# A change to a kernel

A Trainium2 kernel in Tile. Each change is traced through the code before it is run; then its result is given, and at the end why.

## The inputs

From the reference program:

~~~python
D_MODEL = 1024
BATCH = 1
SEQ = 1024
DEPTH = 1
N_META = 16
GLA_HEADS = 4
GLA_DK = D_MODEL // 2
GLA_DV = D_MODEL
GLA_DKH = GLA_DK // GLA_HEADS
GLA_DVH = GLA_DV // GLA_HEADS
GLA_RANK = 16
GATE_TAU = 16.0
CHUNK = 64
META_PAD = CHUNK - N_META
CONF_CH = D_MODEL
CONF_K = 31
D_FF = 2816
FFN_K = 3
IN_WIDTHS = (GLA_DK, GLA_DK, GLA_DV, GLA_DV, GLA_RANK, 2 * CONF_CH, D_MODEL, D_MODEL)
N_IN = sum(IN_WIDTHS)
RMS_EPS = 1e-6
LN_EPS = 1e-5
kernel_name = "gla_conformer_gated_hybrid_block"
_drawn_inputs = setup_inputs
def setup_inputs(seed: int = 0) -> dict:
    key = jax.random.key(seed)
    ks = jax.random.split(key, 24)
    nrm = lambda k, shape, s: jax.random.normal(k, shape, jnp.float32) * s
    return {
        "x": nrm(ks[0], (BATCH, SEQ, D_MODEL), 1.0),
        "meta_tokens": nrm(ks[1], (N_META, D_MODEL), 1.0),
        "norm_mix_g": 1.0 + nrm(ks[2], (DEPTH, D_MODEL), 0.02),
        "w_in": nrm(ks[3], (DEPTH, D_MODEL, N_IN), D_MODEL ** -0.5),
        "w_alpha_up": nrm(ks[4], (DEPTH, GLA_RANK, GLA_DK), GLA_RANK ** -0.5),
        "b_alpha": nrm(ks[5], (DEPTH, GLA_DK), 0.1),
        "gla_norm_g": 1.0 + nrm(ks[6], (DEPTH, GLA_DV), 0.02),
        "w_gla_o": nrm(ks[7], (DEPTH, GLA_DV, D_MODEL), GLA_DV ** -0.5),
        "conf_dw_w": nrm(ks[8], (DEPTH, CONF_K, CONF_CH), CONF_K ** -0.5),
        "conf_dw_b": nrm(ks[9], (DEPTH, CONF_CH), 0.02),
        "conf_ln_g": 1.0 + nrm(ks[10], (DEPTH, CONF_CH), 0.02),
        "conf_ln_b": nrm(ks[11], (DEPTH, CONF_CH), 0.02),
        "w_conf_o": nrm(ks[12], (DEPTH, CONF_CH, D_MODEL), CONF_CH ** -0.5),
        "w_out": nrm(ks[13], (DEPTH, D_MODEL, D_MODEL), D_MODEL ** -0.5),
        "norm_ffn_g": 1.0 + nrm(ks[14], (DEPTH, D_MODEL), 0.02),
        "w_up": nrm(ks[15], (DEPTH, D_MODEL, 2 * D_FF), D_MODEL ** -0.5),
        "ffn_dw_w": nrm(ks[16], (DEPTH, FFN_K, D_FF), FFN_K ** -0.5),
        "ffn_dw_b": nrm(ks[17], (DEPTH, D_FF), 0.02),
        "w_down": nrm(ks[18], (DEPTH, D_FF, D_MODEL), D_FF ** -0.5),
        "final_norm_g": 1.0 + nrm(ks[19], (D_MODEL,), 0.02),
    }
def setup_inputs(seed=0):
    import zlib
    import numpy as np
    out = dict(_drawn_inputs(seed))
    spreads = {}
    factors = {'norm_mix_g': 3.497,
     'b_alpha': 3.729,
     'gla_norm_g': 8.0,
     'conf_dw_b': 19.407,
     'conf_ln_g': 59.064,
     'conf_ln_b': 64.0,
     'norm_ffn_g': 12.124,
     'ffn_dw_b': 16.78,
     'final_norm_g': 8.046}
    for name, (base, spread) in spreads.items():
        noise = np.random.default_rng([zlib.crc32(name.encode()), seed]).standard_normal(out[name].shape)
        drawn = base * np.exp(spread * noise) if base else spread * noise
        out[name] = __import__('jax').numpy.asarray(drawn.astype(out[name].dtype))
    for name, factor in factors.items():
        out[name] = (out[name] * factor).astype(out[name].dtype)
    return out
~~~

## The kernel

This version passes the check below.

~~~python
from collections import deque
from contextlib import ExitStack
import numpy as np
import concourse.bass as bass
import concourse.tile as tile
from concourse import mybir
from concourse.masks import make_identity
F32 = mybir.dt.float32
F32R = mybir.dt.float32r
U8 = mybir.dt.uint8
AF = mybir.ActivationFunctionType
ALU = mybir.AluOpType
P = 128
D = 1024
KT = D // P
SEQ = 1024
META = 16
L = SEQ + META
T0 = META - 2
LQ = L - T0
HEADS = 4
DVH = 256
CH = 128
NCH = SEQ // CH
TAU = 16.0
CONV_K = 31
DFF = 2816
FT = DFF // P
G = 2
RMS_EPS = 1e-6
LN_EPS = 1e-5
SLOT = 1056
CHUNKS_S = [(0, 256), (256, 392), (648, 392)]
CHUNKS_L = [(0, 348), (348, 346), (694, 346)]
HT = 516
QT = HT // 2
CHUNKS_H = [(0, QT), (QT, QT), (HT, QT), (HT + QT, LQ - HT - QT)]
CHUNKS_Q = [(0, 342), (342, 342), (684, 342)]
BANDS = [64, 32, 16]
FINE = [8, 4, 2, 1]
PV = {}
_o = 0
for _n, _w in [("mix_g", KT), ("b_alpha", HEADS), ("gla_g", KT), ("dw_w", KT * CONV_K), ("dw_b", KT),
               ("ln_g", KT), ("ln_b", KT), ("ffn_g", KT), ("fdw_w", FT * 3), ("fdw_b", FT), ("fin_g", KT)]:
    PV[_n] = _o
    _o += _w
NPV = _o
def level_masks():
    m = np.zeros((P, len(FINE), CH), np.float32)
    j, i = np.arange(P)[:, None], np.arange(P)[None, :]
    for n, s in enumerate(FINE):
        m[:, n] = (j // (2 * s) == i // (2 * s)) & (j % (2 * s) < s) & (i % (2 * s) >= s)
    return m.reshape(P, -1)
def build(ctx, tc, xT, w_mix, w_o3, w_up, w_dn, w_au, pvec, masks, outT):
    nc = tc.nc
    V, S, PO, PE = nc.vector, nc.scalar, nc.gpsimd, nc.tensor
    cst = ctx.enter_context(tc.tile_pool(name="cst", bufs=1))
    slots = ctx.enter_context(tc.tile_pool(name="slots", bufs=35))
    wraw = ctx.enter_context(tc.tile_pool(name="wraw", bufs=2))
    wspl = ctx.enter_context(tc.tile_pool(name="wspl", bufs=3))
    sm = ctx.enter_context(tc.tile_pool(name="sm", bufs=2))
    uid = [0]
    banks = {}
    def open_banks(**pools):
        if "stack" in banks:
            banks["stack"].close()
        banks["stack"] = ExitStack()
        for name, (bufs, width) in pools.items():
            uid[0] += 1
            pool = tc.tile_pool(name=f"{name}_{uid[0]}", bufs=bufs, space=bass.MemoryType.PSUM)
            banks[name] = (banks["stack"].enter_context(pool), width)
    dr = ctx.enter_context(tc.tile_pool(name="dr", bufs=1, space=bass.MemoryType.DRAM))
    def slot(dt=F32, nm="s"):
        uid[0] += 1
        return slots.tile([P, SLOT], dt, tag="slot", name=f"{nm}_{uid[0]}")
    def bank(name):
        uid[0] += 1
        pool, width = banks[name]
        return pool.tile([P, width], F32, tag=name, name=f"{name}_{uid[0]}")
    def psum():
        return bank("mm")
    def psumg():
        return bank("g")
    open_banks(mm=(4, 512), g=(4, 512))
    def small(shape, tag, dt=F32, bufs=None):
        uid[0] += 1
        return sm.tile(shape, dt, tag=tag, name=f"{tag}_{uid[0]}", bufs=bufs)
    def tmp512():
        return small([P, 520], "t512", bufs=6)
    pv = cst.tile([P, NPV], F32, name="pv")
    ones = cst.tile([P, P], F32, name="ones")
    V.memset(ones, 1.0 / D)
    ident = cst.tile([P, P], F32, name="ident")
    make_identity(nc, ident)
    msk = cst.tile([P, len(FINE) * CH], U8, name="msk")
    Pt = cst.tile([P, SEQ], F32, name="Pt")
    PO.memset(Pt, 0.0)
    wau = cst.tile([P, 512], F32R, name="wau")
    nhalf = cst.tile([P, 16], F32, name="nhalf")
    V.memset(nhalf, -0.5)
    nba = cst.tile([P, HEADS], F32, name="nba")
    def pcol(name, i):
        return pv[:, PV[name] + i : PV[name] + i + 1]
    epsr = cst.tile([P, 1], F32, name="epsr")
    V.memset(epsr, RMS_EPS)
    epsl = cst.tile([P, 1], F32, name="epsl")
    V.memset(epsl, LN_EPS)
    def exp_ln_tables():
        tc.keep_in_program_order(S.preload_act_table_set("natural_log_exp_and_others"))
    def load_alpha(src):
        with tc.high_priority(offset=4000):
            raw = wraw.tile([P, 1024], F32, tag="raw", name="wr_a")
            hl = wspl.tile([P, 1024], F32R, tag="hi", name="wh_a")
            nc.sync.dma_start(raw, src)
            S.activation(hl, raw, AF.Copy)
            lo, full = (t.rearrange("p (k n) -> p k n", n=P)[:, :, 96:112] for t in (hl, raw))
            V.tensor_tensor(lo, full, lo.bitcast(F32), op=ALU.subtract)
        return hl, None
    def load_raw(src):
        uid[0] += 1
        raw = wraw.tile([P, 1024], F32, tag="raw", name=f"wr_{uid[0]}")[:, : src.shape[-1]]
        nc.sync.dma_start(raw, src)
        return raw
    def split_w(raw, eng=None):
        uid[0] += 1
        n = raw.shape[-1]
        hi = wspl.tile([P, 1024], F32R, tag="hi", name=f"wh_{uid[0]}")[:, :n]
        lo = wspl.tile([P, 1024], F32R, tag="lo", name=f"wl_{uid[0]}")[:, :n]
        S.activation(hi, raw, AF.Copy)
        (eng or V).tensor_tensor(lo, raw, hi.bitcast(F32), op=ALU.subtract)
        return hi, lo
    def load_w(src, eng=None):
        with tc.high_priority(offset=4000):
            return split_w(load_raw(src), eng)
    def mm3(out, whi, wlo, pairs, cols, first=True, last=True):
        n = len(pairs)
        c0, c1 = cols
        if wlo is None:
            for k, (wk, (hi, lo)) in enumerate(pairs):
                PE.matmul(out, whi[:, wk], hi[:, c0:c1], start=k == 0, stop=False)
                PE.matmul(out, whi[:, wk], lo[:, c0:c1], start=False, stop=k == n - 1)
            return
        for k, (wk, (hi, lo)) in enumerate(pairs):
            PE.matmul(out, whi[:, wk], hi[:, c0:c1], start=first and k == 0, stop=False)
            PE.matmul(out, whi[:, wk], lo[:, c0:c1], start=False, stop=False)
            PE.matmul(out, wlo[:, wk], hi[:, c0:c1], start=False, stop=last and k == n - 1)
    def operand(t, n=2 * HT, eng=None):
        hi, lo = slot(F32R, "oph"), slot(F32R, "opl")
        split(t[:, :n], hi[:, :n], lo[:, :n], eng)
        return hi, lo
    def block(w, act, chunks, off, evac):
        whi, wlo = w
        pairs = [(slice(k * P, (k + 1) * P), act[k]) for k in range(KT)]
        for c0, n in chunks:
            pt = psum()
            mm3(pt[:, :n], whi, wlo, pairs, (off + c0, off + c0 + n))
            evac(pt[:, :n], c0, n)
            tick()
    def blocks_by_chunk(items, act):
        ws = [next_w() for _ in items]
        for c in range(len(items[0][0])):
            for (whi, wlo), (chunks, off, evac) in zip(ws, items):
                c0, n = chunks[c]
                pairs = [(slice(k * P, (k + 1) * P), act[k]) for k in range(KT)]
                pt = psum()
                mm3(pt[:, :n], whi, wlo, pairs, (off + c0, off + c0 + n))
                evac(pt[:, :n], c0, n)
    def split(src, hi, lo, eng=None):
        S.activation(hi, src, AF.Copy)
        (eng or V).tensor_tensor(lo, src, hi.bitcast(F32), op=ALU.subtract)
    def rsqrt_from(pt, out, n, eps, tmp):
        ms, a, _ = tmp
        V.tensor_scalar(ms, pt, eps, None, op0=ALU.add)
        S.activation(a, ms, AF.Ln)
        S.activation(a, a, AF.Exp, scale=-0.5)
        V.tensor_tensor(out, a, a, op=ALU.mult)
        V.scalar_tensor_tensor(out, out, -0.5, ms, op0=ALU.mult, op1=ALU.mult)
        V.scalar_tensor_tensor(out, out, 1.5, a, op0=ALU.add, op1=ALU.mult)
    def chunk_tmps(n):
        return [tmp512()[:, :n] for i in range(2)] + [None]
    conv_q, gla_q, ln_q = deque(), deque(), deque()
    rate = {"conv": 0.0, "gla": 0.0, "ln": 0.0, "conv_due": 0.0, "gla_due": 0.0, "ln_due": 0.0}
    def step(q):
        while q:
            if next(q[0], None) is not None:
                return
            q.popleft()
    def tick():
        for name, q in (("gla", gla_q), ("conv", conv_q), ("ln", ln_q)):
            rate[name + "_due"] = min(rate[name + "_due"] + rate[name], 64.0) if q else 0.0
            while rate[name + "_due"] >= 1.0 and q:
                step(q)
                rate[name + "_due"] -= 1.0
    def drain(q):
        while q:
            step(q)
    exp_ln_tables()
    xs = [slot(nm="x") for _ in range(KT)]
    u = [(slot(F32R, "uh"), slot(F32R, "ul")) for _ in range(KT)]
    for ci, (c0, n) in enumerate(CHUNKS_S):
        with tc.high_priority(offset=0 if ci else 20000):
            for k in range(KT):
                nc.sync.dma_start(xs[k][:, c0 : c0 + n], xT[k, :, c0 : c0 + n])
        if ci == 0:
            nc.scalar.dma_start(pv, pvec)
    wraw_a = slot(nm="wau")
    nc.scalar.dma_start(wraw_a[:, :512], w_au)
    S.activation(wau, wraw_a[:, :512], AF.Copy)
    V.tensor_tensor(wau[64:80, :], wraw_a[64:80, :512], wau[64:80, :].bitcast(F32), op=ALU.subtract)
    mraw = slot(nm="mraw")
    nc.scalar.dma_start(mraw[:, : len(FINE) * CH], masks)
    V.tensor_copy(msk, mraw[:, : len(FINE) * CH])
    V.tensor_scalar(nba, pv[:, PV["b_alpha"] : PV["b_alpha"] + HEADS], -1.0, None, op0=ALU.mult)
    for c0, n in CHUNKS_S:
        pt = psumg()
        for k in range(0, KT, 2):
            xa, xb = (xs[k + e][:, c0 : c0 + n] for e in range(2))
            sa, sb = tmp512(), tmp512()
            S.activation(sa[:, :n], xa, AF.Square)
            V.tensor_tensor(sb[:, :n], xb, xb, op=ALU.mult)
            V.tensor_tensor(sa[:, :n], sa[:, :n], sb[:, :n], op=ALU.add)
            PE.matmul(pt[:, :n], ones, sa[:, :n], start=(k == 0), stop=(k == KT - 2))
        rs = tmp512()
        rsqrt_from(pt[:, :n], rs[:, :n], n, RMS_EPS, chunk_tmps(n))
        for k in range(KT):
            xc = xs[k][:, c0 : c0 + n]
            V.scalar_tensor_tensor(xc, xc, pcol("mix_g", k), rs[:, :n], op0=ALU.mult, op1=ALU.mult)
            split(xc, u[k][0][:, c0 : c0 + n], u[k][1][:, c0 : c0 + n], PO if k % 2 else V)
    NB_A, NB_Q, NB_K, NB_V, NB_R, NB_C1, NB_C2, NB_G, NB_H = 0, 1, 5, 9, 17, 25, 33, 41, 49
    order = [NB_A]
    for h in range(HEADS):
        order += [NB_Q + h, NB_K + h, NB_V + 2 * h, NB_V + 2 * h + 1]
        for i in (2 * h, 2 * h + 1):
            order += [NB_C2 + i, NB_C1 + i]
        if h:
            order += [NB_R + 2 * h - 2, NB_R + 2 * h - 1]
    order += [NB_G + i for i in range(8)] + [NB_R + 6, NB_R + 7] + [NB_H + i for i in range(8)]
    seq = [w_mix[i] for i in order]
    w_alpha = seq[0]
    seq += [w_o3[i] for i in range(16)]
    seq += [w_o3[16 + i] for _ in range(2) for i in range(8)]
    wq = deque()
    wpos = [0]
    def next_w(ahead=1):
        while wpos[0] < len(seq) and len(wq) < ahead + 1:
            src = seq[wpos[0]]
            wq.append(load_alpha(src) if src is w_alpha else load_w(src, PO if wpos[0] < 51 else V))
            wpos[0] += 1
        return wq.popleft()
    y_d = [dr.tile([P, LQ], F32, name=f"y_d{i}") for i in range(KT)]
    og_d = [dr.tile([P, LQ], F32, name=f"og_d{i}") for i in range(KT)]
    gg_d = [dr.tile([P, LQ], F32, name=f"gg_d{i}") for i in range(KT)]
    gc_d = [dr.tile([P, LQ], F32, name=f"gc_d{i}") for i in range(KT)]
    a_sb = slot(F32R, "a")
    def ev_a(pt, c0, n):
        sl = slice(c0, c0 + n)
        S.activation(a_sb[:, sl], pt, AF.Copy)
        V.tensor_tensor(a_sb[32:48, sl], pt[32:48], a_sb[32:48, sl].bitcast(F32), op=ALU.subtract)
    def copy_ev(dst, scale=1.0):
        return lambda pt, c0, n: S.activation(dst[:, c0 : c0 + n], pt, AF.Copy, scale=scale)
    q, k = slot(nm="q"), slot(nm="k")
    blocks_by_chunk([(CHUNKS_S, 0, ev_a), ([(max(a - T0, 0), n - (0 if a else T0)) for a, n in CHUNKS_S], T0,
                                           copy_ev(q, float(P) ** -0.5)), (CHUNKS_S, 0, copy_ev(k))], u)
    def log_alpha(h):
        r = slot(nm="r")
        l = slot(nm="l")
        nb = slot(nm="nb")
        for c0, n in CHUNKS_L:
            pt = psumg()
            PE.matmul(pt[:, :n], wau[:, h * P : (h + 1) * P], a_sb[:, c0 : c0 + n], start=True, stop=True)
            S.activation(r[:, c0 : c0 + n], pt[:, :n], AF.Relu, bias=nba[:, h : h + 1], scale=-1.0)
            S.activation(l[:, c0 : c0 + n], pt[:, :n], AF.Abs, bias=pcol("b_alpha", h))
        S.activation(l[:, :L], l[:, :L], AF.Exp, scale=-1.0)
        S.activation(l[:, :L], l[:, :L], AF.Ln, bias=1.0)
        for c0, n in [(0, META)] + [(META + i * CH, CH) for i in range(NCH)]:
            V.tensor_tensor_scan(nb[:, c0 : c0 + n], r[:, c0 : c0 + n], l[:, c0 : c0 + n], initial=0.0,
                                 op0=ALU.add, op1=ALU.add)
        return nb
    ysum = slot(nm="ysum")
    def conv(i, c):
        y = slot(nm="y")
        V.tensor_scalar(y[:, :LQ], c[:, 0:LQ], pcol("dw_w", i * CONV_K), pcol("dw_b", i), op0=ALU.mult, op1=ALU.add)
        yield 1
        for j in range(1, CONV_K):
            V.scalar_tensor_tensor(y[:, :LQ], c[:, j : j + LQ], pcol("dw_w", i * CONV_K + j), y[:, :LQ],
                                   op0=ALU.mult, op1=ALU.add)
            yield 1
        nc.sync.dma_start(y_d[i], y[:, :LQ])
        if i == 0:
            PO.tensor_copy(ysum[:, :LQ], y[:, :LQ])
        else:
            PO.tensor_tensor(ysum[:, :LQ], ysum[:, :LQ], y[:, :LQ], op=ALU.add)
        yield 1
    def c_pair(i):
        sg = slot(nm="sg")
        c = slot(nm="c")
        PO.memset(c[:, 0:META], 0.0)
        block(next_w(), u, CHUNKS_L, 0,
              lambda pt, c0, n: S.activation(sg[:, c0 : c0 + n], pt, AF.Sigmoid))
        block(next_w(), u, CHUNKS_L, 0,
              lambda pt, c0, n: V.tensor_tensor(c[:, META + c0 : META + c0 + n], pt, sg[:, c0 : c0 + n], op=ALU.mult))
        conv_q.append(conv(i, c))
    def gla(h, q, k, vt):
        nb = log_alpha(h)
        yield 1
        kx = k[:, META : META + SEQ]
        qx = q[:, 1 : 1 + SEQ]
        nx = nb[:, META : META + SEQ]
        np_ = nb[:, META - 1 : META - 1 + SEQ]
        vtok = [slot(nm="vt"), slot(nm="vt")]
        vmeta = small([16, DVH], "vmeta", bufs=1)
        pt = psumg()
        for d in range(2):
            PE.transpose(pt[:16, d * P : (d + 1) * P], vt[d][:, :META], ident)
        S.activation(vmeta, pt[:16, :DVH], AF.Copy)
        for c2 in range(4):
            pt = psumg()
            for e in range(2):
                for d in range(2):
                    t0 = META + (2 * c2 + e) * CH
                    PE.transpose(pt[:, e * DVH + d * P : e * DVH + (d + 1) * P], vt[d][:, t0 : t0 + CH], ident)
            S.activation(vtok[c2 // 2][:, (c2 % 2) * 512 : (c2 % 2) * 512 + 512], pt, AF.Copy)
            yield 1
        def vc(c):
            return vtok[c // 4][:, (c % 4) * DVH : (c % 4 + 1) * DVH]
        nx3 = nx.rearrange("p (c t) -> p c t", t=CH)
        dec = small([P, NCH], "dec")
        S.activation(dec, nx3[:, :, CH - 1 : CH].rearrange("p c t -> p (c t)"), AF.Exp, scale=-1.0 / TAU)
        kd = slot(nm="kd")
        kd3 = kd[:, :SEQ].rearrange("p (c t) -> p c t", t=CH)
        V.tensor_tensor(kd3, nx3[:, :, CH - 1 : CH].broadcast_to([P, NCH, CH]), nx3, op=ALU.subtract)
        S.activation(kd[:, :SEQ], kd[:, :SEQ], AF.Exp, scale=-1.0 / TAU)
        V.tensor_tensor(kd[:, :SEQ], kd[:, :SEQ], kx, op=ALU.mult)
        qd = slot(nm="qd")
        S.activation(qd[:, :SEQ], np_, AF.Exp, scale=-1.0 / TAU)
        V.memset(qd[:, :SEQ].rearrange("p (c t) -> p c t", t=CH)[:, :, 0:1], 1.0)
        V.tensor_tensor(qd[:, :SEQ], qd[:, :SEQ], qx, op=ALU.mult)
        yield 1
        km = small([P, 32], "km")
        V.tensor_tensor(km[:, 0:16], nb[:, 15:16].broadcast_to([P, 16]), nb[:, 0:16], op=ALU.subtract)
        V.tensor_tensor(km[:, 16:31], nb[:, 14:15].broadcast_to([P, 15]), nb[:, 0:15], op=ALU.subtract)
        S.activation(km[:, 0:31], km[:, 0:31], AF.Exp, scale=-1.0 / TAU)
        V.tensor_tensor(km[:, 0:16], km[:, 0:16], k[:, 0:16], op=ALU.mult)
        V.tensor_tensor(km[:, 16:31], km[:, 16:31], k[:, 0:15], op=ALU.mult)
        pm = psumg()
        PE.matmul(pm[:15, 0:1], km[:, 16:31], q[:, 0:1], start=True, stop=True)
        PE.transpose(pm[:16, P : 2 * P], km[:, 0:16], ident)
        pms = small([16, 2], "pms")
        V.memset(pms, 0.0)
        V.tensor_copy(pms[:15, 0:1], pm[:15, 0:1])
        qe = small([P, 2], "qe")
        V.memset(qe, 0.0)
        V.tensor_copy(qe[:, 1:2], q[:, LQ - 1 : LQ])
        kmT = small([16, P], "kmT", bufs=1)
        S.activation(kmT, pm[:16, P : 2 * P], AF.Copy)
        po = psumg()
        PE.matmul(po[:, :DVH], kmT, vmeta, start=True, stop=True)
        st = small([P, DVH], "st", bufs=3)
        V.tensor_copy(st, po[:, :DVH])
        ss = small([P, NCH + 1], "ss")
        V.memset(ss, 1.0)
        yield 1
        kdT = slot(nm="kdT")
        for c4 in range(2):
            pt = psumg()
            for e in range(4):
                c = c4 * 4 + e
                PE.transpose(pt[:, e * P : (e + 1) * P], kd[:, c * CH : (c + 1) * CH], ident)
            S.activation(kdT[:, c4 * 512 : c4 * 512 + 512], pt, AF.Copy)
            yield 1
        def level(s):
            kv = kx.rearrange("p (b t) -> p b t", t=2 * s)
            qv = qx.rearrange("p (b t) -> p b t", t=2 * s)
            nv = nx.rearrange("p (b t) -> p b t", t=2 * s)
            pv_ = np_.rearrange("p (b t) -> p b t", t=2 * s)
            E = slot(nm="E")
            Ev = E[:, :SEQ].rearrange("p (b t) -> p b t", t=2 * s)
            ref = nv[:, :, s - 1 : s].broadcast_to([P, SEQ // (2 * s), s])
            V.tensor_tensor(Ev[:, :, 0:s], ref, nv[:, :, 0:s], op=ALU.subtract)
            PO.tensor_tensor(Ev[:, :, s : 2 * s], pv_[:, :, s : 2 * s], ref, op=ALU.subtract)
            S.activation(E[:, :SEQ], E[:, :SEQ], AF.Exp, scale=-1.0 / TAU)
            V.tensor_tensor(Ev[:, :, 0:s], Ev[:, :, 0:s], kv[:, :, 0:s], op=ALU.mult)
            PO.tensor_tensor(Ev[:, :, s : 2 * s], Ev[:, :, s : 2 * s], qv[:, :, s : 2 * s], op=ALU.mult)
            return E
        Pc = Pt.rearrange("p (c t) -> p c t", t=CH)
        for s in BANDS:
            X = level(s)
            yield 1
            pt = psumg()
            w = NCH * s
            for c in range(NCH):
                for b in range(64 // s):
                    t0 = c * CH + 2 * s * b
                    PE.matmul(pt[2 * s * b : 2 * s * b + s, c * s : (c + 1) * s], X[:, t0 : t0 + s],
                              X[:, t0 + s : t0 + 2 * s], start=True, stop=True)
            for b in range(64 // s):
                p0 = 2 * s * b
                src = pt[p0 : p0 + s, :w].rearrange("p (c t) -> p c t", t=s)
                dst = Pc[p0 : p0 + s, :, p0 + s : p0 + 2 * s]
                if b % 2:
                    S.activation(dst, src, AF.Copy)
                else:
                    V.tensor_copy(dst, src)
            yield 1
        for n, s in enumerate(FINE):
            if s > 1:
                X = level(s)
                yield 1
                lt, rt = X, X
            else:
                lt, rt = kx, qx
            for c4 in range(2):
                pt = psumg()
                for e in range(4):
                    sl = slice((c4 * 4 + e) * CH, (c4 * 4 + e + 1) * CH)
                    PE.matmul(pt[:, e * CH : (e + 1) * CH], lt[:, sl], rt[:, sl], start=True, stop=True)
                mk = msk[:, n * CH : (n + 1) * CH].rearrange("p (b t) -> p b t", t=2 * s)[:, :, s : 2 * s]
                for e in range(4):
                    sl = slice((c4 * 4 + e) * CH, (c4 * 4 + e + 1) * CH)
                    V.copy_predicated(
                        Pt[:, sl].rearrange("p (b t) -> p b t", t=2 * s)[:, :, s : 2 * s], mk,
                        pt[:, e * CH : (e + 1) * CH].rearrange("p (b t) -> p b t", t=2 * s)[:, :, s : 2 * s])
                yield 1
        o = [slot(nm="o"), slot(nm="o")]
        for c in range(NCH):
            op = psumg()
            PE.matmul(op[:, :DVH], qd[:, c * CH : (c + 1) * CH], st, start=True, stop=False)
            PE.matmul(op[:, :DVH], Pt[:, c * CH : (c + 1) * CH], vc(c), start=False, stop=True)
            kv_ps = psumg()
            PE.matmul(kv_ps[:, :DVH], kdT[:, c * CH : (c + 1) * CH], vc(c), start=True, stop=True)
            st2 = small([P, DVH], "st", bufs=3)
            V.scalar_tensor_tensor(st2, st, dec[:, c : c + 1], kv_ps[:, :DVH], op0=ALU.mult, op1=ALU.add)
            st = st2
            oc = o[c // 4][:, (c % 4) * DVH : (c % 4 + 1) * DVH]
            S.activation(oc, op[:, :DVH], AF.Copy)
            junk = small([P, DVH], "junk", bufs=1)
            S.activation(junk, op[:, :DVH], AF.Square, accum_out=ss[:, c : c + 1])
            yield 1
        om_ps = psumg()
        PE.matmul(om_ps[:2, :DVH], pms, vmeta, start=True, stop=False)
        PE.matmul(om_ps[:2, :DVH], qe, st, start=False, stop=True)
        om = small([2, DVH], "om", bufs=1)
        junk = small([P, DVH], "junk", bufs=1)
        S.activation(om, om_ps[:2, :DVH], AF.Copy)
        S.activation(junk[:2, :], om, AF.Square, accum_out=ss[:2, NCH : NCH + 1])
        rst = small([P, NCH + 1], "rst")
        V.tensor_scalar(rst, ss, 1.0 / DVH, RMS_EPS, op0=ALU.mult, op1=ALU.add)
        PO.tensor_tensor(rst, rst, nhalf[:, : NCH + 1], op=ALU.pow)
        for c in range(NCH):
            oc = o[c // 4][:, (c % 4) * DVH : (c % 4 + 1) * DVH]
            V.tensor_scalar(oc, oc, rst[:, c : c + 1], None, op0=ALU.mult)
        V.tensor_scalar(om, om, rst[:2, NCH : NCH + 1], None, op0=ALU.mult)
        yield 1
        for d in range(2):
            og = slot(nm="og")
            gcol = pcol("gla_g", 2 * h + d)
            pt = psumg()
            PE.transpose(pt[:, 0:2], om[:, d * P : (d + 1) * P], ident[:2, :2])
            S.activation(og[:, 0 : LQ : LQ - 1], pt[:, 0:2], AF.Copy, scale=gcol)
            for c4 in range(2):
                pt = psumg()
                for e in range(4):
                    PE.transpose(pt[:, e * P : (e + 1) * P], o[c4][:, e * DVH + d * P : e * DVH + (d + 1) * P], ident)
                S.activation(og[:, 1 + c4 * 512 : 1 + c4 * 512 + 512], pt, AF.Copy, scale=gcol)
            ogs[2 * h + d] = og
            yield 1
    ogs = {}
    def r_block(i):
        og = ogs.pop(i)
        sr = slot(nm="sr")
        def ev(pt, c0, n):
            sl = slice(c0, c0 + n)
            S.activation(sr[:, sl], pt, AF.Silu)
            PO.tensor_tensor(og[:, sl], og[:, sl], sr[:, sl], op=ALU.mult)
        block(next_w(), u, CHUNKS_Q, T0, ev)
        nc.sync.dma_start(og_d[i], og[:, :LQ])
    rate["conv"], rate["gla"] = 2.2, 1.4
    for h in range(HEADS):
        vt = [slot(nm="vT"), slot(nm="vT")]
        if h:
            q, k = slot(nm="q"), slot(nm="k")
            block(next_w(), u, CHUNKS_Q, T0, copy_ev(q, float(P) ** -0.5))
            block(next_w(), u, CHUNKS_L, 0, copy_ev(k))
        for d in range(2):
            block(next_w(), u, CHUNKS_L, 0, copy_ev(vt[d]))
        c_pair(2 * h)
        c_pair(2 * h + 1)
        drain(gla_q)
        if h:
            for i in (2 * h - 2, 2 * h - 1):
                r_block(i)
        gla_q.append(gla(h, q, k, vt))
    ys = [None] * KT
    def layer_norm():
        for i in range(KT):
            ys[i] = slot(nm="yr")
            nc.sync.dma_start(ys[i][:, :LQ], y_d[i])
        m = slot(nm="mean")
        for c0, n in CHUNKS_Q:
            pt = psumg()
            PE.matmul(pt[:, :n], ones, ysum[:, c0 : c0 + n], start=True, stop=True)
            S.activation(m[:, c0 : c0 + n], pt[:, :n], AF.Copy)
        yield 1
        sums = [slot(nm="s2a"), slot(nm="s2b")]
        for i in range(KT):
            V.tensor_tensor(ys[i][:, :LQ], ys[i][:, :LQ], m[:, :LQ], op=ALU.subtract)
            acc = sums[i % 2]
            if i < 2:
                S.activation(acc[:, :LQ], ys[i][:, :LQ], AF.Square)
            else:
                q2 = slot(nm="q2")
                S.activation(q2[:, :LQ], ys[i][:, :LQ], AF.Square)
                (V if i % 2 else PO).tensor_tensor(acc[:, :LQ], acc[:, :LQ], q2[:, :LQ], op=ALU.add)
            yield 1
        exp_ln_tables()
        for c0, n in CHUNKS_Q:
            pt = psumg()
            PE.matmul(pt[:, :n], ones, sums[0][:, c0 : c0 + n], start=True, stop=False)
            PE.matmul(pt[:, :n], ones, sums[1][:, c0 : c0 + n], start=False, stop=True)
            rsqrt_from(pt[:, :n], m[:, c0 : c0 + n], n, LN_EPS, chunk_tmps(n))
            yield 1
        for i in range(KT):
            V.tensor_tensor(ys[i][:, :LQ], ys[i][:, :LQ], m[:, :LQ], op=ALU.mult)
            S.activation(ys[i][:, :LQ], ys[i][:, :LQ], AF.Silu, bias=pcol("ln_b", i), scale=pcol("ln_g", i))
            yield 1
    def gate_block(dst):
        t = slot(nm="gate")
        block(next_w(), u, CHUNKS_Q, T0,
              lambda pt, c0, n: S.activation(t[:, c0 : c0 + n], pt, AF.Sigmoid))
        nc.sync.dma_start(dst, t[:, :LQ])
    def reload(src, nm):
        t = slot(nm=nm)
        nc.sync.dma_start(t[:, :LQ], src)
        return t
    def split_all(raws):
        out = [(slot(F32R, "sh"), slot(F32R, "sl")) for _ in raws]
        for c0, n in CHUNKS_Q:
            for raw, (hi, lo) in zip(raws, out):
                split(raw[:, c0 : c0 + n], hi[:, c0 : c0 + n], lo[:, c0 : c0 + n])
        return out
    for i in range(KT):
        gate_block(gg_d[i])
    drain(gla_q)
    for i in (6, 7):
        r_block(i)
    drain(conv_q)
    ln_q.append(layer_norm())
    rate["ln"] = 1.1
    for i in range(KT):
        if i == KT - 1:
            drain(ln_q)
            ogr = [reload(og_d[j], "ogr") for j in range(KT)]
        gate_block(gc_d[i])
    ogp = split_all(ogr)
    br = []
    for i in range(KT):
        gg = reload(gg_d[i], "gg")
        block(next_w(), ogp, CHUNKS_Q, 0,
              lambda pt, c0, n: V.tensor_tensor(gg[:, c0 : c0 + n], pt, gg[:, c0 : c0 + n], op=ALU.mult))
        br.append(gg)
    cfp = split_all(ys)
    mg = [[], []]
    for i in range(KT):
        gc = reload(gc_d[i], "gc")
        if i % 2 == 0:
            for half in mg:
                half.append((slot(F32R, "mh"), slot(F32R, "ml")))
        def ev(pt, c0, n):
            sl = slice(c0, c0 + n)
            d0 = (i % 2) * HT + c0 % HT
            hi, lo = mg[c0 // HT][i // 2]
            V.tensor_tensor(gc[:, sl], pt, gc[:, sl], op=ALU.mult)
            V.tensor_tensor(gc[:, sl], gc[:, sl], br[i][:, sl], op=ALU.add)
            split(gc[:, sl], hi[:, d0 : d0 + n], lo[:, d0 : d0 + n])
        block(next_w(), cfp, CHUNKS_H, 0, ev)
    def pair_cols(t, c0, n):
        return t[:, : 2 * HT].rearrange("p (k t) -> p k t", t=HT)[:, :, c0 : c0 + n]
    h1_d = [dr.tile([P, LQ], F32, name=f"h1_d{i}") for i in range(KT)]
    un = [[], []]
    exp_ln_tables()
    def normalise(hf, hh, chunks, sums):
        width = chunks[-1][0] + chunks[-1][1]
        un[hf] = [slot(nm="un") for _ in range(KT // 2)]
        rs = tmp512()
        for (c0, n), sq in zip(chunks, sums):
            pt = psumg()[:, :n]
            PE.matmul(pt, ones, sq[:, :n], start=True, stop=True)
            rsqrt_from(pt, rs[:, c0 : c0 + n], n, RMS_EPS, chunk_tmps(n))
        for j in (2, 3, 0, 1):
            if width < HT:
                V.memset(pair_cols(un[hf][j], width, HT - width), 0.0)
            for e in range(2):
                V.scalar_tensor_tensor(pair_cols(un[hf][j], 0, width)[:, e], pair_cols(hh[j], 0, width)[:, e],
                                       pcol("ffn_g", 2 * j + e), rs[:, :width], op0=ALU.mult, op1=ALU.mult)
    due = None
    for hf in range(2):
        hh = [slot(nm="hh") for _ in range(KT // 2)]
        width = min(HT, LQ - hf * HT)
        for i in range(KT):
            nc.sync.dma_start(pair_cols(hh[i // 2], 0, width)[:, i % 2], xT[i, :, T0 + hf * HT : T0 + hf * HT + width])
        chunks = [(c0 - hf * HT, n) for c0, n in CHUNKS_H[2 * hf : 2 * hf + 2]]
        sums = [tmp512() for _ in chunks]
        for i in range(KT):
            whi, wlo = next_w()
            for c, (c0, n) in enumerate(chunks):
                pt = psum()[:, :n]
                for k in range(KT):
                    a0 = (k % 2) * HT + c0
                    mm3(pt, whi, wlo, [(slice(k * P, (k + 1) * P), mg[hf][k // 2])], (a0, a0 + n), k == 0, k == KT - 1)
                h = pair_cols(hh[i // 2], c0, n)[:, i % 2]
                V.tensor_tensor(h, pt, h, op=ALU.add)
                if i == 0:
                    S.activation(sums[c][:, :n], h, AF.Square)
                else:
                    sq = tmp512()
                    S.activation(sq[:, :n], h, AF.Square)
                    (V if i == KT - 1 else PO).tensor_tensor(sums[c][:, :n], sums[c][:, :n], sq[:, :n], op=ALU.add)
            nc.sync.dma_start(h1_d[i][:, hf * HT : hf * HT + width], pair_cols(hh[i // 2], 0, width)[:, i % 2])
            if hf and i == 1:
                normalise(*due)
                B11, B21 = ([operand(t) for t in un[0][a : a + 2]] for a in (0, 2))
        due = (hf, hh, chunks, sums)
    normalise(*due)
    w = slice(0, 2 * HT)
    B22 = [operand(t) for t in un[1][2:]]
    T = {1: [], 2: [], 3: [], 4: []}
    for j in range(2):
        V.tensor_tensor(un[0][j][:, w], un[1][j][:, w], un[0][j][:, w], op=ALU.subtract)
        T[1].append(operand(un[0][j]))
    for j in range(2):
        V.tensor_tensor(un[0][j][:, w], un[1][2 + j][:, w], un[0][j][:, w], op=ALU.subtract)
        (PO if j else V).tensor_tensor(un[1][j][:, w], un[1][2 + j][:, w], un[1][j][:, w], op=ALU.subtract)
        T[3].append(operand(un[1][j], eng=PO))
    for j in range(2):
        T[2].append(operand(un[0][j]))
        V.tensor_tensor(un[0][2 + j][:, w], un[0][2 + j][:, w], un[0][j][:, w], op=ALU.subtract)
        T[4].append(operand(un[0][2 + j], eng=PO))
    open_banks(prod=(4, 1024))
    act_d = [dr.tile([P, SEQ], F32, name=f"act_d{f}") for f in range(FT)]
    def unit_weights(f):
        r1 = load_raw(w_up[f])
        w1 = split_w(r1)
        yield w1
        r2 = load_raw(w_up[FT + f])
        a11, a12, a21, a22 = r1[:, :512], r1[:, 512:], r2[:, :512], r2[:, 512:]
        sb = slot(nm="sw")
        s1, s2, s3, s4 = Pt[:, 512:], Pt[:, :512], sb[:, :512], sb[:, 512:1024]
        PO.tensor_tensor(s1, a21, a22, op=ALU.add)
        PO.tensor_tensor(s2, s1, a11, op=ALU.subtract)
        V.tensor_tensor(s3, a11, a21, op=ALU.subtract)
        V.tensor_tensor(s4, a12, s2, op=ALU.subtract)
        yield None
        if f < 2:
            w34 = split_w(sb[:, :1024], PO)
            w21 = split_w(Pt)
        else:
            w21 = split_w(Pt)
            w34 = split_w(sb[:, :1024], PO)
        w2 = split_w(a22)
        yield w1, w21, w34, w2
    def product(w, c0, op):
        pt = bank("prod")
        whi, wlo = w
        for q in range(2):
            for k in range(4):
                hi, lo = op[k // 2]
                a0 = (k % 2) * HT + q * QT
                mm3(pt[:, q * 512 : q * 512 + QT], whi, wlo, [(slice(c0 + k * P, c0 + (k + 1) * P), (hi, lo))],
                    (a0, a0 + QT), k == 0, k == 3)
        return pt.rearrange("p (q t) -> p q t", t=512)[:, :, :QT]
    def halves(t):
        return t.rearrange("p (q t) -> p q t", t=QT)
    def unit_head(w1):
        p1 = halves(tmp512()[:, :HT])
        a = slot(nm="fa")
        S.activation(p1, product(w1, 0, B11), AF.Copy)
        V.tensor_tensor(halves(a[:, :HT]), product(w1, 512, B21), p1, op=ALU.add)
        return p1, a
    def unit(f, ws, head):
        w1, w21, w34, w2 = ws
        t2, t3, t4 = (halves(tmp512()[:, :HT]) for _ in range(3))
        b = slot(nm="fb")
        if head:
            p1, a = head
            p3 = product(w34, 512, B22)
            p5 = product(w21, 512, T[1])
            p7 = product(w34, 0, T[3])
            V.tensor_tensor(t2, product(w21, 0, T[2]), p1, op=ALU.add)
        else:
            p1 = halves(tmp512()[:, :HT])
            a = slot(nm="fa")
            S.activation(p1, product(w1, 0, B11), AF.Copy)
            V.tensor_tensor(t2, product(w21, 0, T[2]), p1, op=ALU.add)
            V.tensor_tensor(halves(a[:, :HT]), product(w1, 512, B21), p1, op=ALU.add)
            p5 = product(w21, 512, T[1])
            p3 = p7 = None
        a1, b0, b1 = (halves(t[:, c : c + HT]) for t, c in ((a, HT), (b, 0), (b, HT)))
        V.tensor_tensor(t4, p5, t2, op=ALU.add)
        V.tensor_tensor(t3, p7 if head else product(w34, 0, T[3]), t2, op=ALU.add)
        V.tensor_tensor(b1, p5, t3, op=ALU.add)
        V.tensor_tensor(a1, p3 if head else product(w34, 512, B22), t4, op=ALU.add)
        V.tensor_tensor(b0, product(w2, 0, T[4]), t3, op=ALU.add)
        y = slot(nm="fy")
        V.tensor_scalar(y[:, :SEQ], a[:, 0:SEQ], pcol("fdw_w", 3 * f), pcol("fdw_b", f), op0=ALU.mult, op1=ALU.add)
        for j in (1, 2):
            V.scalar_tensor_tensor(y[:, :SEQ], a[:, j : j + SEQ], pcol("fdw_w", 3 * f + j), y[:, :SEQ],
                                   op0=ALU.mult, op1=ALU.add)
        S.activation(y[:, :SEQ], y[:, :SEQ], AF.Silu)
        V.tensor_tensor(y[:, :SEQ], y[:, :SEQ], b[:, 2 : 2 + SEQ], op=ALU.mult)
        nc.sync.dma_start(act_d[f], y[:, :SEQ])
    with tc.high_priority(offset=4000):
        wg = [unit_weights(0), unit_weights(1)]
        w1s = [next(wg[0])]
        next(wg[0])
        w1s.append(next(wg[1]))
        ws = [next(wg[0])]
        next(wg[1])
        ws.append(next(wg[1]))
    heads = [unit_head(w) for w in w1s]
    for f in range(FT):
        if 1 <= f < FT - 1:
            with tc.high_priority(offset=4000):
                ws.append(list(unit_weights(f + 1))[-1])
        unit(f, ws.pop(0), heads.pop(0) if heads else None)
    open_banks(mm=(4, 512), g=(4, 512))
    on_pool = (2, 5)
    pieces = [(0, 8), (8, 16), (16, FT)]
    groups = [(0, 1), (2, 3), (4, 5), (6,), (7,)]
    seq[:] = [w_dn[n][:, a * P : b * P] for _ in range(2) for ns in groups for a, b in pieces for n in ns]
    wpos[0] = len(order)
    seq[:0] = [None] * len(order)
    def load_acts(hf):
        out = []
        for j in range(FT // 2):
            raw = slot(nm="ar")
            for e in range(2):
                nc.sync.dma_start(raw[:, e * 512 : (e + 1) * 512], act_d[2 * j + e][:, hf * 512 : (hf + 1) * 512])
            out.append(operand(raw, 1024))
        return out
    def finish(hf, c0, cn, h2, pt):
        rs = tmp512()[:, :cn]
        rsqrt_from(pt, rs, cn, RMS_EPS, chunk_tmps(cn))
        yield 1
        for m in range(KT):
            h = h2[m // 2][:, (m % 2) * 512 + c0 : (m % 2) * 512 + c0 + cn]
            if m in on_pool:
                PO.tensor_tensor(h, h, rs, op=ALU.mult)
            else:
                V.scalar_tensor_tensor(h, h, pcol("fin_g", m), rs, op0=ALU.mult, op1=ALU.mult)
            (nc.sync if m % 2 else nc.scalar).dma_start(outT[m, :, hf * 512 + c0 : hf * 512 + c0 + cn], h)
            yield 1
    due = iter(())
    for hf in range(2):
        acts = load_acts(hf)
        h2 = [slot(nm="h2") for _ in range(KT // 2)]
        chunks = [(0, 256), (256, 256)] if hf else [(0, 512)]
        stats = [psumg()[:, :cn] for _, cn in chunks]
        odd = [None] * len(chunks)
        def column(n):
            return h2[n // 2][:, (n % 2) * 512 : (n % 2) * 512 + 512]
        def rows(pt, n, piece, w, c0, cn):
            for f in range(*pieces[piece]):
                a0 = (f % 2) * 512 + c0
                mm3(pt, w[0], w[1], [(slice(f % 8 * P, (f % 8 + 1) * P), acts[f // 2])], (a0, a0 + cn),
                    f == 0, f == FT - 1)
        def collect(pt, n, c0, cn):
            h = column(n)
            V.tensor_tensor(h[:, c0 : c0 + cn], pt, h[:, c0 : c0 + cn], op=ALU.add)
            for c, (s0, sn) in enumerate(chunks):
                if c0 <= s0 and s0 + sn <= c0 + cn:
                    sq = tmp512()[:, :sn]
                    S.activation(sq, h[:, s0 : s0 + sn], AF.Square)
                    if n in (0, 2, 4):
                        odd[c] = sq
                    else:
                        if n < 6:
                            V.tensor_tensor(sq, sq, odd[c], op=ALU.add)
                        PE.matmul(stats[c], ones, sq, start=n == 1, stop=n == KT - 1)
            if n in on_pool:
                S.activation(h, h, AF.Copy, scale=pcol("fin_g", n))
        for ns in groups:
            for n in ns:
                nc.sync.dma_start(column(n), h1_d[n][:, 2 + hf * 512 : 2 + (hf + 1) * 512])
            if ns == (KT - 1,):
                ws = [next_w(2) for _ in pieces]
                for ci, (c0, cn) in enumerate(chunks):
                    pt = psum()[:, :cn]
                    for piece in range(len(pieces)):
                        rows(pt, KT - 1, piece, ws[piece], c0, cn)
                    collect(pt, KT - 1, c0, cn)
                    if ci + 1 < len(chunks):
                        for _ in finish(hf, c0, cn, h2, stats[ci]):
                            pass
            else:
                pts = [psum() for _ in ns]
                for piece in range(len(pieces)):
                    for pt, n in zip(pts, ns):
                        rows(pt, n, piece, next_w(2), 0, 512)
                for pt, n in zip(pts, ns):
                    collect(pt, n, 0, 512)
            for _ in range(3 * len(ns)):
                next(due, None)
        for _ in due:
            pass
        due = finish(hf, *chunks[-1], h2, stats[-1])
    for _ in due:
        pass
    banks["stack"].close()
def blocks(w):
    k, n = w.shape
    return w.reshape(k // P, P, n // P, P).transpose(2, 1, 0, 3).reshape(n // P, P, k)
def kernel(**inputs):
    import concourse.bacc as bacc
    from concourse.bass_utils import run_bass_kernel_spmd
    a = {k: np.asarray(v) for k, v in inputs.items()}
    f = lambda n: a[n][0]
    xT = np.concatenate([a["meta_tokens"], a["x"][0]], axis=0).T.reshape(KT, P, L)
    w_in = f("w_in")
    wa = np.zeros((D, P), w_in.dtype)
    w_au = np.zeros((P, 512), w_in.dtype)
    for p in range(0, P, 32):
        wa[:, p : p + 16] = w_in[:, 3072:3088]
        w_au[p : p + 16] = f("w_alpha_up")
    w_mix = blocks(np.concatenate([wa, w_in[:, :3072], w_in[:, 3088:]], axis=1))
    w_o3 = np.concatenate([blocks(f("w_gla_o")), blocks(f("w_conf_o")), blocks(f("w_out"))], axis=0)
    w_up = blocks(f("w_up"))
    w_dn = blocks(f("w_down"))
    cols = lambda v: v.reshape(-1, P).T
    taps = lambda w: w.T.reshape(-1, P, w.shape[0]).transpose(1, 0, 2).reshape(P, -1)
    pvec = np.concatenate([
        cols(f("norm_mix_g")), cols(f("b_alpha")), cols(f("gla_norm_g")), taps(f("conf_dw_w")), cols(f("conf_dw_b")),
        cols(f("conf_ln_g")), cols(f("conf_ln_b")), cols(f("norm_ffn_g")), taps(f("ffn_dw_w")), cols(f("ffn_dw_b")),
        cols(a["final_norm_g"])], axis=1)
    arrays = {"xT": xT, "w_mix": w_mix, "w_o3": w_o3, "w_up": w_up, "w_dn": w_dn, "w_au": w_au,
              "pvec": pvec, "masks": level_masks()}
    arrays = {k: np.ascontiguousarray(v) for k, v in arrays.items()}
    nc = bacc.Bacc("TRN2", target_bir_lowering=False, num_devices=1)
    args = [nc.dram_tensor(f"in_{k}", v.shape, mybir.dt.from_np(v.dtype), kind="ExternalInput").ap()
            for k, v in arrays.items()]
    outT = nc.dram_tensor("outT", (KT, P, SEQ), F32, kind="ExternalOutput").ap()
    with tile.TileContext(nc) as tc, ExitStack() as ctx:
        build(ctx, tc, *args, outT)
    r = run_bass_kernel_spmd(nc, [{f"in_{k}": v for k, v in arrays.items()}], core_ids=[0])
    got = np.asarray(r.results[0]["outT"])
    return np.ascontiguousarray(got.reshape(D, SEQ).T).reshape(1, SEQ, D)
~~~

## The check

Each version is built for the chip and then run in the instruction-level simulator with its race detector on. The run must end, and the outputs must be finite and agree with the reference within bounds. A version can fail by a data race, a semaphore race, a deadlock, NaN or inf, wrong values, a read of memory that it has not written, or a refusal by the build. The simulator fills memory that was never written with NaN and refuses most reads of bytes that still belong to an earlier tile. Tile gives a tile its slot at its first write; tiles of one tag take their slots in the order in which the code first writes them, while other ready work may be reordered; a deadlock over slots is found when the kernel is built.

## Change 1, to the kernel above

~~~diff
--- before.py
+++ after.py
@@ -34,6 +34,7 @@
 CHUNKS_L = [(0, 348), (348, 346), (694, 346)]
 HT = 516
 QT = HT // 2
+HEADS_UP = 3
 CHUNKS_H = [(0, QT), (QT, QT), (HT, QT), (HT + QT, LQ - HT - QT)]
 CHUNKS_Q = [(0, 342), (342, 342), (684, 342)]
 BANDS = [64, 32, 16]
@@ -56,7 +57,7 @@
     V, S, PO, PE = nc.vector, nc.scalar, nc.gpsimd, nc.tensor
     cst = ctx.enter_context(tc.tile_pool(name="cst", bufs=1))
     slots = ctx.enter_context(tc.tile_pool(name="slots", bufs=35))
-    wraw = ctx.enter_context(tc.tile_pool(name="wraw", bufs=2))
+    wraw = ctx.enter_context(tc.tile_pool(name="wraw", bufs=3))
     wspl = ctx.enter_context(tc.tile_pool(name="wspl", bufs=3))
     sm = ctx.enter_context(tc.tile_pool(name="sm", bufs=2))
     uid = [0]
@@ -96,7 +97,7 @@
     Pt = cst.tile([P, SEQ], F32, name="Pt")
     PO.memset(Pt, 0.0)
     wau = cst.tile([P, 512], F32R, name="wau")
-    nhalf = cst.tile([P, 16], F32, name="nhalf")
+    nhalf = cst.tile([P, NCH + 1], F32, name="nhalf")
     V.memset(nhalf, -0.5)
     nba = cst.tile([P, HEADS], F32, name="nba")
     def pcol(name, i):
@@ -433,14 +434,14 @@
             st = st2
             oc = o[c // 4][:, (c % 4) * DVH : (c % 4 + 1) * DVH]
             S.activation(oc, op[:, :DVH], AF.Copy)
-            junk = small([P, DVH], "junk", bufs=1)
+            junk = tmp512()[:, :DVH]
             S.activation(junk, op[:, :DVH], AF.Square, accum_out=ss[:, c : c + 1])
             yield 1
         om_ps = psumg()
         PE.matmul(om_ps[:2, :DVH], pms, vmeta, start=True, stop=False)
         PE.matmul(om_ps[:2, :DVH], qe, st, start=False, stop=True)
-        om = small([2, DVH], "om", bufs=1)
-        junk = small([P, DVH], "junk", bufs=1)
+        om = tmp512()[:2, :DVH]
+        junk = tmp512()[:, :DVH]
         S.activation(om, om_ps[:2, :DVH], AF.Copy)
         S.activation(junk[:2, :], om, AF.Square, accum_out=ss[:2, NCH : NCH + 1])
         rst = small([P, NCH + 1], "rst")
@@ -621,20 +622,6 @@
                 B11, B21 = ([operand(t) for t in un[0][a : a + 2]] for a in (0, 2))
         due = (hf, hh, chunks, sums)
     normalise(*due)
-    w = slice(0, 2 * HT)
-    B22 = [operand(t) for t in un[1][2:]]
-    T = {1: [], 2: [], 3: [], 4: []}
-    for j in range(2):
-        V.tensor_tensor(un[0][j][:, w], un[1][j][:, w], un[0][j][:, w], op=ALU.subtract)
-        T[1].append(operand(un[0][j]))
-    for j in range(2):
-        V.tensor_tensor(un[0][j][:, w], un[1][2 + j][:, w], un[0][j][:, w], op=ALU.subtract)
-        (PO if j else V).tensor_tensor(un[1][j][:, w], un[1][2 + j][:, w], un[1][j][:, w], op=ALU.subtract)
-        T[3].append(operand(un[1][j], eng=PO))
-    for j in range(2):
-        T[2].append(operand(un[0][j]))
-        V.tensor_tensor(un[0][2 + j][:, w], un[0][2 + j][:, w], un[0][j][:, w], op=ALU.subtract)
-        T[4].append(operand(un[0][2 + j], eng=PO))
     open_banks(prod=(4, 1024))
     act_d = [dr.tile([P, SEQ], F32, name=f"act_d{f}") for f in range(FT)]
     def unit_weights(f):
@@ -643,19 +630,18 @@
         yield w1
         r2 = load_raw(w_up[FT + f])
         a11, a12, a21, a22 = r1[:, :512], r1[:, 512:], r2[:, :512], r2[:, 512:]
-        sb = slot(nm="sw")
-        s1, s2, s3, s4 = Pt[:, 512:], Pt[:, :512], sb[:, :512], sb[:, 512:1024]
+        s1, s2 = Pt[:, 512:], Pt[:, :512]
         PO.tensor_tensor(s1, a21, a22, op=ALU.add)
         PO.tensor_tensor(s2, s1, a11, op=ALU.subtract)
-        V.tensor_tensor(s3, a11, a21, op=ALU.subtract)
-        V.tensor_tensor(s4, a12, s2, op=ALU.subtract)
+        V.tensor_tensor(a11, a11, a21, op=ALU.subtract)
+        V.tensor_tensor(a12, a12, s2, op=ALU.subtract)
         yield None
-        if f < 2:
-            w34 = split_w(sb[:, :1024], PO)
+        if f < HEADS_UP:
+            w34 = split_w(r1, PO)
             w21 = split_w(Pt)
         else:
             w21 = split_w(Pt)
-            w34 = split_w(sb[:, :1024], PO)
+            w34 = split_w(r1, PO)
         w2 = split_w(a22)
         yield w1, w21, w34, w2
     def product(w, c0, op):
@@ -709,16 +695,30 @@
         V.tensor_tensor(y[:, :SEQ], y[:, :SEQ], b[:, 2 : 2 + SEQ], op=ALU.mult)
         nc.sync.dma_start(act_d[f], y[:, :SEQ])
     with tc.high_priority(offset=4000):
-        wg = [unit_weights(0), unit_weights(1)]
-        w1s = [next(wg[0])]
-        next(wg[0])
-        w1s.append(next(wg[1]))
-        ws = [next(wg[0])]
-        next(wg[1])
-        ws.append(next(wg[1]))
+        wg = [unit_weights(f) for f in range(HEADS_UP)]
+        w1s = [next(w) for w in wg]
     heads = [unit_head(w) for w in w1s]
+    w = slice(0, 2 * HT)
+    B22 = [operand(t) for t in un[1][2:]]
+    T = {1: [], 2: [], 3: [], 4: []}
+    for j in range(2):
+        V.tensor_tensor(un[0][j][:, w], un[1][j][:, w], un[0][j][:, w], op=ALU.subtract)
+        T[1].append(operand(un[0][j]))
+    for j in range(2):
+        V.tensor_tensor(un[0][j][:, w], un[1][2 + j][:, w], un[0][j][:, w], op=ALU.subtract)
+        (PO if j else V).tensor_tensor(un[1][j][:, w], un[1][2 + j][:, w], un[1][j][:, w], op=ALU.subtract)
+        T[3].append(operand(un[1][j], eng=PO))
+    for j in range(2):
+        T[2].append(operand(un[0][j]))
+        V.tensor_tensor(un[0][2 + j][:, w], un[0][2 + j][:, w], un[0][j][:, w], op=ALU.subtract)
+        T[4].append(operand(un[0][2 + j], eng=PO))
+    ws = []
+    for w in wg:
+        with tc.high_priority(offset=4000):
+            next(w)
+            ws.append(next(w))
     for f in range(FT):
-        if 1 <= f < FT - 1:
+        if HEADS_UP - 1 <= f < FT - 1:
             with tc.high_priority(offset=4000):
                 ws.append(list(unit_weights(f + 1))[-1])
         unit(f, ws.pop(0), heads.pop(0) if heads else None)
~~~

### Trace

1. The hunks in order:
 - `HEADS_UP = 3`: a new module constant.
 - Pool `wraw`: `bufs` goes from 2 to 3, tag `raw`, 4096 B per buffer.
 - `nhalf`: from 16 columns to `NCH + 1` = 9.
 - `gla`: `junk` and `om` leave their own tags and become views of `t512` tiles (6 buffers).
 - The block that builds `B22` and `T` leaves its place after `normalise(*due)`.
 - `unit_weights`: tile `sb` goes; s3 and s4 are written in place over `a11` and `a12`, which are `r1`; `w34` is split from `r1`; the test becomes `f < HEADS_UP`.
 - Prologue: three generators each run to their first yield, then three `unit_head` calls, then the `B22`/`T` block, then per generator the second and third yields.
 - Main loop: weights are built ahead from `HEADS_UP - 1 <= f`.

2. SBUF space, per partition, because the old total is close to the limit.
 - slots: 35 × 4224 = 147840. wraw new: 3 × 4096 = 12288. wspl: two tags × 3 × 4096 = 24576. Running total 184704.
 - t512: 6 × 2080 = 12480. vmeta 1024, kmT 512, st 3072. Running total 201792.
 - dec, km, pms, qe, ss, rst, each rounded to 32 B and doubled: 64 + 256 + 64 + 64 + 128 + 128 = 704. Running total 202496.
 - cst: pv 396 × 4 = 1584, taken as 1600; ones 512, ident 512, msk 512, Pt 4096, wau 2048, nhalf 64 after rounding, nba, epsr and epsl 96: 9440. Total 211936.
 - The Trainium skill's SBUF page gives about 208 KiB usable, 212992 B. The sum fits with about 1 KiB to spare; dropping `junk` and `om` (2048 B) pays for half of the extra raw buffer.

3. `nhalf` at 9 columns: its reader is `nhalf[:, : NCH + 1]`, exactly 9 columns, and `V.memset(nhalf, -0.5)` writes all of them. This closes.

4. `junk` and `om` in `t512`. Can `om` lose its buffer while still wanted? `om` is written by `S.activation(om, om_ps[:2, :DVH], AF.Copy)` and last read by `PE.transpose(pt[:, 0:2], om[:, d * P : (d + 1) * P], ident[:2, :2])` for d = 1, across yields. Neither `block` evacuation nor `conv` calls `tmp512`. `layer_norm` does, but is queued after `drain(gla_q)`. Tile also holds the buffer until all its accessors are done. `junk[:2, :]` is a view of 256 columns of a 520-column tile, and `om` starts at partition 0 as before. Shapes agree; this closes.

5. Names in the moved block. `B22`, `T` and `un` are used by `unit`, which runs only in the final loop, after the block. `unit_head` needs only `B11` and `B21`, made inside the `hf` loop at `i == 1`. `w = slice(0, 2 * HT)` is consumed before `for w in wg:` rebinds `w`; the comprehension `next(w) for w in wg` has its own scope. Each generator yields w1, then None, then the four-tuple, so the one `next` in the prologue plus two later give `ws` the tuples. Weights for f + 1 = 3 are first built at f = 2, with three already in `ws`. The indices agree.

6. In-place s3 and s4. `PO.tensor_tensor(s2, s1, a11, op=ALU.subtract)` reads the old `a11` before `V.tensor_tensor(a11, a11, a21, op=ALU.subtract)` overwrites it; the write after read is tracked by Tile. `w1`'s split of `r1` also comes earlier. `a12` is overwritten after s2 exists. `split_w(r1, PO)` then sees s3 in the low half and s4 in the high half, as `sb` did. Values are right.

7. `wspl`, tags `hi` and `lo`, 3 each. Three w1 splits fill both tags. The fourth, unit 0's `w34`, needs one of them released, such as w1(0). Its last readers are `product(w1, 0, B11)` and `product(w1, 512, B21)` in `unit_head`, since `unit` with a head never uses `w1`. Those products depend on nothing later, so this tag moves on.

8. `wraw`, tag `raw`, 3 buffers. First writes in code order in the new prologue:
 - `w1s = [next(w) for w in wg]` runs `r1 = load_raw(w_up[f])` for f = 0, 1, 2: buffers 0, 1 and 2.
 - `next(w)` for unit 0 then runs `r2 = load_raw(w_up[FT + f])`: a fourth tile.
 
 Question: which buffer is free for r2(0)? Earlier tiles of the tag, from the `next_w` loads, end with their splits and are out of the way. The three r1 tiles remain.

9. Release of r1(0). Its accessors are the DMA, the w1 split, then `PO.tensor_tensor(s2, s1, a11, ...)`, the two in-place V subtractions and `split_w(r1, PO)`. `V.tensor_tensor(a11, a11, a21, op=ALU.subtract)` reads `a21`, a slice of r2(0); s2 needs s1, which is `a21 + a22`. So r1(0) cannot be released before r2(0) has been loaded.

10. Release of r1(1) and r1(2). They have the same later accessors, needing r2(1) and r2(2). Those tiles come after r2(0) in the tag's order of first writes, so they get no buffer before it. Hence r2(0) waits for one of r1(0), r1(1), r1(2), and each of these waits for r2(0) directly or through the order. The cycle has no exit: four live tiles are needed and three exist.

11. Does reordering or priority break it? Other ready work may move, but the tag's first writes stay in code order, and a release waits for every accessor. The printed old prologue shows why two buffers sufficed: `next(wg[0])` twice came before `next(wg[1])`, and s3 and s4 went to `sb`, so r1(0) was released before r1(1) was loaded. The new order loads all three r1 tiles first and also extends r1's life through the `w34` split.

12. Remaining places, briefly. Slots: `B11`, `B21`, `B22` and `T` need 28 tiles; three head `a` tiles, `b` and `y` make 33 of 35; `un` tiles leave as T is built. t512: three p1 plus t2, t3, t4 make at most 6 of 6. PSUM: `prod` is 4 × 4096 B, all 8 banks, unchanged.

13. Ranking. The only fault found is the slot cycle on tag `raw`, and it is met on every schedule, before any simulated value exists. Space closes at 211936 B, the riskiest of the other items. The forecast is that the build finds a deadlock at r2(0), the load of `w_up[FT + 0]`.

Verdict before the run: it deadlocks (chance of passing: 3 in 100).

### Result

The version deadlocked.

~~~text
DeadlockException: Deadlock detected!
Tile wr_1140_10509 (needed by I-10510, InstDMACopy from kernel.py::123) is waiting for a slot of tag 'raw' of pool 'wraw' (bufs=3); all of that tag's slots are held by wr_1102_10281, wr_1104_10287, wr_1106_10293.
If the tiles on a line above must be live at the same time, raise bufs= for their tag or give some of them another tag.
  line 841, in kernel: with tile.TileContext(nc) as tc, ExitStack() as ctx:
~~~

## Trying a fix

Steps 8 to 10 found this cycle: wr_1140_10509 is r2(0), and wr_1102_10281, wr_1104_10287 and wr_1106_10293 are the three r1 tiles filling `bufs=3`. Loading `r1` again for the head units lets each early tile end at its w1 split; a fourth buffer exceeds the space.

~~~diff
--- before.py
+++ after.py
@@ -629,4 +629,6 @@
         w1 = split_w(r1)
         yield w1
+        if f < HEADS_UP:
+            r1 = load_raw(w_up[f])
         r2 = load_raw(w_up[FT + f])
         a11, a12, a21, a22 = r1[:, :512], r1[:, 512:], r2[:, :512], r2[:, 512:]
~~~

The first three raw tiles now end at their w1 splits, so a reloaded r1 and r2 need two of three buffers. Their splits need only `wspl` buffers that the heads release, so the next pair follows. The in-place values stay the same. No tile is added to `slots`, and the space total stays at 211936 B. That margin of about 1 KiB, and t512 at up to 6 of 6, are the remaining risks; a pass is likely. Chance of passing: 86 in 100.

The patched version passed the check.

The run confirms that the deadlock on tag `raw` is gone and the values agree; it was not run on a chip. The patch cures the fault, undoing no line; it gives up single loads, since blocks 0 to 2 of `w_up` load twice. Holding r2 in `slots`, where `sb` was, is another place, untested. The forecast's "only `wspl` buffers that the heads release" holds for unit 0; units 1 and 2 wait on products in `unit`.

## Why change 1 failed

The deciding rule, from the way Tile gives slots, is that a buffer is freed only after all accessors of its tile, while first writes of a tag keep code order. Before the change, unit 0's sums were computed into `sb` and `Pt` before unit 1's first load, so two `raw` buffers were enough.

On a chip. The build stops while the instructions are being ordered, so no program exists and nothing reaches a chip.

The trace in hindsight. Steps 8 to 10 decided it, and the message bears them out.

Step 5 is false in "with three already in `ws`": at f = 2, units 0 and 1 have been popped, so one tuple is left before the append. Step 5 is also false in saying that `un` is used by `unit`: of the three names `unit` reads only `B22` and `T`, while `un` is read by the moved block that builds them. The verdict depends on neither.

The space sum of step 2 recounts to 211936 B. The other closures on `om`, `junk`, tag `hi` and the slots name no second fault; the patched version keeps every line of the change and passes, which settles those in the simulator only, and no run tested a hunk alone.

To carry over. When code, such as generators advanced together to their first yield, first writes several tiles of one tag before a further tile of that tag, count the tiles whose remaining accessors wait for that further tile, directly or through the tag's order, and add one for it; the sum must not exceed `bufs`. In-place reuse that adds such an accessor belongs in that count; here the computation of s2 already reads `a11` after the load of r2, so the cycle stands without the in-place reuse.
